# A change to a kernel

A Trainium2 kernel in raw Bass. Each change is traced through the code before it is run; then its result is given, and at the end why.

## The inputs

From the reference program:

~~~python
D_MODEL = 1024
BATCH = 1
SEQ = 1024
DEPTH = 1
N_META = 16
WINDOW = 128
BLOCK = 128
PREFIX = BLOCK
PAD_FRONT = PREFIX - N_META
ATT_HEADS = 8
ATT_KV_HEADS = 2
ATT_HEAD_DIM = 64
ATT_GROUP = ATT_HEADS // ATT_KV_HEADS
ATT_Q = ATT_HEADS * ATT_HEAD_DIM
ATT_KV = ATT_KV_HEADS * ATT_HEAD_DIM
DN_HEADS = 4
DN_HEAD_DIM = 128
DN_W = DN_HEADS * DN_HEAD_DIM
DN_CHUNK = 64
CONV_WIDTH = 4
D_FF = -(-8 * D_MODEL // (3 * 256)) * 256
RMS_EPS = 1e-6
IN_SIZES = (ATT_Q, ATT_KV, ATT_KV, DN_W, DN_W, DN_W, DN_W, DN_HEADS, DN_HEADS, D_MODEL, D_MODEL)
IN_WIDTH = ATT_Q + 2 * ATT_KV + 4 * DN_W + 2 * DN_HEADS + 2 * D_MODEL
kernel_name = "hybrid_swa_sink_gated_deltanet_parallel"
_drawn_inputs = setup_inputs
def setup_inputs(seed: int = 0) -> dict:
    key = jax.random.key(seed)
    ks = jax.random.split(key, 20)
    f32 = jnp.float32
    nrm = lambda k, shape, scale: jax.random.normal(k, shape, f32) * scale
    gain = lambda k, shape: 1.0 + 0.02 * jax.random.normal(k, shape, f32)
    dt = jnp.exp(jax.random.uniform(ks[5], (DEPTH, DN_HEADS), f32, jnp.log(1e-3), jnp.log(1e-1)))
    return {
        "x": nrm(ks[0], (BATCH, SEQ, D_MODEL), 1.0),
        "meta_tokens": nrm(ks[1], (N_META, D_MODEL), 1.0),
        "w_in": nrm(ks[2], (DEPTH, D_MODEL, IN_WIDTH), D_MODEL ** -0.5),
        "b_in": nrm(ks[3], (DEPTH, IN_WIDTH), 0.02),
        "conv_w": nrm(ks[4], (DEPTH, CONV_WIDTH, 3 * DN_W), CONV_WIDTH ** -0.5),
        "a_log": jnp.log(jax.random.uniform(ks[6], (DEPTH, DN_HEADS), f32, 1.0, 16.0)),
        "dt_bias": dt + jnp.log(-jnp.expm1(-dt)),
        "dn_norm_w": gain(ks[7], (DEPTH, DN_HEAD_DIM)),
        "att_sinks": nrm(ks[8], (DEPTH, ATT_HEADS), 1.0),
        "w_att_out": nrm(ks[9], (DEPTH, ATT_Q, D_MODEL), ATT_Q ** -0.5),
        "w_dn_out": nrm(ks[10], (DEPTH, DN_W, D_MODEL), DN_W ** -0.5),
        "w_out": nrm(ks[11], (DEPTH, D_MODEL, D_MODEL), D_MODEL ** -0.5),
        "norm_mix_pre": gain(ks[12], (DEPTH, D_MODEL)),
        "norm_mix_post": gain(ks[13], (DEPTH, D_MODEL)),
        "norm_ffn_pre": gain(ks[14], (DEPTH, D_MODEL)),
        "norm_ffn_post": gain(ks[15], (DEPTH, D_MODEL)),
        "w_ffn_in": nrm(ks[16], (DEPTH, D_MODEL, 2 * D_FF), D_MODEL ** -0.5),
        "w_ffn_out": nrm(ks[17], (DEPTH, D_FF, D_MODEL), D_FF ** -0.5),
    }
def setup_inputs(seed=0):
    import zlib
    import numpy as np
    out = dict(_drawn_inputs(seed))
    spreads = {}
    factors = {'dn_norm_w': 3.496,
     'att_sinks': 8.0,
     'norm_mix_post': 3.344,
     'norm_ffn_pre': 3.471,
     'norm_ffn_post': 4.973}
    for name, (base, spread) in spreads.items():
        noise = np.random.default_rng([zlib.crc32(name.encode()), seed]).standard_normal(out[name].shape)
        drawn = base * np.exp(spread * noise) if base else spread * noise
        out[name] = __import__('jax').numpy.asarray(drawn.astype(out[name].dtype))
    for name, factor in factors.items():
        out[name] = (out[name] * factor).astype(out[name].dtype)
    return out
~~~

## The kernel

This version passes the check below. Parts that the changes do not touch are left out, as marked.

~~~python
import concourse.bass as bass
from concourse import mybir
import numpy as np
F32 = mybir.dt.float32
F32R = mybir.dt.float32r
ACT = mybir.ActivationFunctionType
ALU = mybir.AluOpType
AX = mybir.AxisListType
P = 128
D = 1024
KT = D // P
TOK = 1024
NT = TOK // P
META = 16
LW = META + TOK
HALF = 512
# ... lines 17 to 20 left out
HD = 64
GRP = 4
Q0, K0, V0, DN0, DZ0, DAB0, G0 = 0, 512, 640, 768, 2304, 2816, 2824
N_KV, N_Q, N_DN, N_DZ, N_G, N_MERGE, N_OUT, N_FF = 0, 2, 6, 18, 22, 38, 46, 54
FF_GROUPS = [8, 8, 6]
R_BIAS, R_BG, R_PRE, R_POST, R_FPRE, R_FPOST, R_DNW, R_CONV = 0, 22, 38, 46, 54, 62, 70, 71
# ... lines 27 to 47 left out
def filled(op, c):
# ... lines 49 to 54 left out
    done = len(ops_in(0, lane)) + len(ops_in(1, lane))
# ... lines 56 to 58 left out
def build(nc, x, meta, w_in, b_in, conv_w, a_log, dt_bias, dn_norm_w, att_sinks, w_att, w_dn, w_out,
# ... lines 60 to 72 left out
    def region(start, size):
        cur = [start]
        def take(name, shape, dt=F32):
            n = 4 * int(np.prod(shape[1:]))
            t = at(name, shape, dt, cur[0])
            cur[0] += (n + 31) // 32 * 32
            assert cur[0] <= start + size, (name, cur[0] - start, size)
            return t
        return take
    raw = keep("w_raw", [P, 2, KT, P])
    whi = keep("w_hi", [P, 2, KT, P], F32R)
    wlo = keep("w_lo", [P, 2, KT, P], F32R)
    ident = keep("ident", [P, P])
    upper = keep("upper_ones", [P, P])
    ones = keep("ones", [P, P])
# ... lines 88 to 92 left out
    params = keep("params", [P, P])
# ... lines 94 to 109 left out
    R0 = top[0]
    R1 = R0 + 2 * KT * LW * 4
    R2 = R1 + 65536
# ... lines 113 to 115 left out
    take = region(R0, R1 - R0)
    h_hi = take("h_hi", [P, KT, LW], F32R)
    h_lo = take("h_lo", [P, KT, LW], F32R)
    take = region(R1, R2 - R1)
# ... lines 120 to 130 left out
    take = region(R2, R3 - R2)
# ... lines 132 to 135 left out
    take = region(R3, end - R3)
    xsq = take("x_square", [P, 2, D])
    take = region(R2 - 4 * NT * D, 4 * NT * D)
    xin = take("x_in", [P, NT, D])
    take = region(R2, R3 - R2)
# ... lines 141 to 143 left out
    take = region(R3, end - R3)
    sqc = take("qk_squares", [P, 2, LW])
    take = region(R0, R1 - R0)
# ... lines 147 to 155 left out
    take = region(R3, end - R3)
    buf.update({k: take("b_" + k, [P, DH, P]) for k in ("TT1", "attT1", "vb1", "kd1")})
    take = region(R2, R3 - R2)
    ya = take("y_att", [P, GRP, TOK])
    yd = take("y_dn", [P, DH, TOK])
    take = region(R0, R1 - R0)
    y_hi = take("y_hi", [P, KT, TOK], F32R)
    y_lo = take("y_lo", [P, KT, TOK], F32R)
    take = region(R1, R2 - R1)
    m_hi = take("m_hi", [P, KT, TOK], F32R)
    m_lo = take("m_lo", [P, KT, TOK], F32R)
    take = region(R2, R3 - R2)
    gin = take("gates_in", [P, 2, 2, TOK])
    mt = take("merge_parts", [P, 2, TOK])
# ... lines 170 to 184 stand in the diff
    facc = take("ffn_sum", [P, KT, TOK])
# ... lines 186 to 192 stand in the diff
    AS, APB = 0, 2
    def sem(name):
        return nc.alloc_semaphore(name)
    raw_in = [sem("raw_in0"), sem("raw_in1")]
    w_hi, w_lo = sem("w_hi"), sem("w_lo")
    mm_done = sem("mm_done")
    evac = [sem("evac0"), sem("evac1")]
    x_in = [sem("x_in0"), sem("x_in1")]
    x_sum, x_rs, x_nrm, x_tr, x_wt, x_hi, x_lo = (sem("x_sum"), sem("x_rs"), sem("x_nrm"), sem("x_tr"), sem("x_wt"),
                                                  sem("x_hi"), sem("x_lo"))
    par_in, par_tr, par_ok, wd_in, wd_h, wd_l = (sem("par_in"), sem("par_tr"), sem("par_ok"), sem("wd_in"),
                                                 sem("wd_h"), sem("wd_l"))
    consts, bc_in = sem("consts"), sem("bc_in")
    conv_in, conv_ok, silu_ok = sem("conv_in"), sem("conv_ok"), sem("silu_ok")
    dz_ok, gz_ok = sem("dz_ok"), sem("gz_ok")
    stored = [sem("stored0"), sem("stored1")]
    dab_mm, dab_add, dab_act, dab_g, cum_mm, cols_ok = (sem("dab_mm"), sem("dab_add"), sem("dab_act"), sem("dab_g"),
                                                        sem("cum_mm"), sem("cols_ok"))
    full = [sem("lane0_full"), sem("lane1_full"), sem("lane2_full")]
    free = [sem("lane0_read"), sem("lane1_read"), sem("lane2_read")]
    s_full, s_free, p_full, p_free = sem("score_full"), sem("score_read"), sem("probT_full"), sem("probT_read")
    qkv_in = [sem("qkv_in0"), sem("qkv_in1")]
    qk_sq, qk_sum, norm_ok, col_ok = sem("qk_sq"), sem("qk_sum"), sem("norm_ok"), sem("col_ok")
    sq_ok, rr_ok, a1_ok, a2_ok, dt_ok, dl_ok, dlb_ok, de_ok, m1_ok, w1_ok, dn_ok = (
        sem("sq_ok"), sem("rr_ok"), sem("a1_ok"), sem("a2_ok"), sem("dt_ok"), sem("dl_ok"), sem("dlb_ok"),
        sem("de_ok"), sem("m1_ok"), sem("w1_ok"), sem("dn_ok"))
    o_ok, osq_ok, ored_ok, of_ok, on_ok = sem("o_ok"), sem("osq_ok"), sem("ored_ok"), sem("of_ok"), sem("on_ok")
    win_ok, sc_ok, nm_ok, ex_ok, rec_ok, pr_ok = (sem("win_ok"), sem("sc_ok"), sem("nm_ok"), sem("ex_ok"),
                                                  sem("rec_ok"), sem("pr_ok"))
# ... lines 222 to 235 stand in the diff
        if isinstance(value, int) and value <= 0:
            return
        eng.wait_ge(s, value)
    def settle(eng):
        eng.wait_ge(consts, 1)
    def steps(eng, first, last, body, peel=0):
        for n in range(first, first + peel):
            body(n, n // 2, n % 2)
        s = first + peel
        if s == last:
            return
        assert (last - s) % 2 == 0
        if last - s == 2:
            for n in (s, s + 1):
                body(n, n // 2, n % 2)
            return
        with eng.Fori(0, (last - s) // 2) as i:
            for u in (0, 1):
                body(i * 2 + (s + u), i + (s + u) // 2, (s + u) % 2)
# ... lines 255 to 259 left out
    def delta_bank(op):
        return ps[:, 5 + lane_of(op), :].rearrange("p (h c) -> p h c", h=DH)
    def banks(b, n=2):
        return ps[:, b:b + n, :].rearrange("p a b -> p (a b)")
    def split_hi(n1, m1, u1):
        wait(nc.scalar, raw_in[u1], (m1 + 1) * 48)
        wait(nc.scalar, mm_done, n1 - 1)
        nc.scalar.activation(whi[:, u1], raw[:, u1], ACT.Copy).then_inc(w_hi, 1)
    def split_lo(n1, m1, u1):
        wait(nc.vector, w_hi, n1 + 1)
# ... lines 270 to 289 stand in the diff
    @block.sync
    def _(sp):
        sp.dma_start(xmeta[:], meta).then_inc(x_in[0], 16)
        sp.dma_start(xin[:, 0, :], x[0:P, :]).then_inc(x_in[1], 16)
        bq = b_in[Q0:Q0 + 512].rearrange("(g j c) -> g j c", g=2, c=HD)
        sp.dma_start(prow[0:GRP, 0:HD], bq[0]).then_inc(par_in, 16)
        sp.dma_start(prow[0:GRP, HD:P], bq[1]).then_inc(par_in, 16)
        for dst, cnt, src in ((GRP, 18, b_in[K0:DAB0]), (R_BG, 16, b_in[G0:G0 + 2048]), (R_PRE, 8, n_pre),
                              (R_POST, 8, n_post), (R_FPRE, 8, f_pre), (R_FPOST, 8, f_post), (R_DNW, 1, dn_norm_w),
                              (R_CONV, 48, conv_w.rearrange("k c -> (k c)"))):
            sp.dma_start(prow[dst:dst + cnt, :], src.rearrange("(t p) -> t p", p=P)).then_inc(par_in, 16)
        def load(n, m, u, pieces):
            wait(sp, w_lo, n - 1)
            for dst, src in pieces:
                sp.dma_start(dst, src).then_inc(raw_in[u], 48 // len(pieces))
# ... lines 305 to 308 left out
        def q_w2(n, m, u):
            j = n - N_Q
            wait(sp, w_lo, n - 1)
# ... lines 312 to 319 left out
        def merge_w(n, m, u):
            wait(sp, w_lo, n - 1)
            c = (n - N_MERGE) * P
            for g in range(2):
                src = w_att[g * GRP * HD:(g + 1) * GRP * HD, bass.ds(c, P)].rearrange("(j p) c -> p j c", p=HD)
                sp.dma_start(raw[g * HD:(g + 1) * HD, u, 0:4, :], src).then_inc(raw_in[u], 16)
# ... lines 326 to 329 left out
        def x_load(t, m, u):
            sp.wait_ge(x_in[u], m * 16)
            sp.dma_start(xin[:, bass.ds(t - 1, 1), :].rearrange("p a c -> p (a c)"),
                         x[bass.ds((t - 1) * P, P), :]).then_inc(x_in[u], 16)
# ... lines 334 to 336 left out
        for dst, src in ((dab_b, b_in[DAB0:DAB0 + 8]), (dtb, dt_bias), (alog, a_log), (sink, att_sinks)):
            sp.dma_start(dst[:], src.rearrange("(a c) -> a c", a=1).to_broadcast([P, src.shape[0]])).then_inc(bc_in, 16)
# ... lines 339 to 343 left out
        def store_qkv(j, parity):
            sp.wait_ge(silu_ok, j + 1)
            sp.dma_start(qkv_d[bass.ds(j, 1)].rearrange("a p c -> p (a c)"), cs[:, parity, :]).then_inc(stored[parity], 16)
# ... lines 347 to 369 left out
        sp.wait_ge(mm_done, N_MERGE)
# ... lines 371 to 373 left out
        def chunk_load(c, m, u):
            if isinstance(c, int) and c == 2:
                sp.wait_ge(full[lane_of("dS")], filled("dS", 0))
            elif not (isinstance(c, int) and c == 1):
                wait(sp, full[lane_of("P1")], filled("P1", c - 2))
# ... lines 379 to 399 left out
        sp.wait_ge(mm_done, N_OUT)
        sp.dma_start(xtok[:], x.rearrange("(t p) d -> p t d", p=P)).then_inc(xt_in, 16)
        steps(sp, N_OUT + 2, N_FF, out_w)
        def ffn_weights(n0, s0, sz):
# ... lines 404 to 406 left out
            def out_w2(n, m, u):
                load(n, m, u, [(raw[:, u, 0:sz, :],
                                w_fo[s0 * P:(s0 + sz) * P, bass.ds((n - n0 - 2 * sz) * P, P)]
                                .rearrange("(k p) c -> p k c", p=P))])
            return in_w, out_w2
        n0 = N_FF
        for gi, sz in enumerate(FF_GROUPS):
            in_w, out_w2 = ffn_weights(n0, sum(FF_GROUPS[:gi]), sz)
            if gi == 0:
                in_w(n0, n0 // 2, 0)
                in_w(n0 + 1, n0 // 2, 1)
                sp.wait_ge(x2_ok, KT)
                sp.dma_start(x2_d.rearrange("t p c -> p t c"), oT[:]).then_inc(x2_st, 16)
                steps(sp, n0 + 2, n0 + 2 * sz, in_w)
            else:
                steps(sp, n0, n0 + 2 * sz, in_w)
            steps(sp, n0 + 2 * sz, n0 + 2 * sz + KT, out_w2)
            n0 += 2 * sz + KT
# ... lines 425 to 436 stand in the diff
        g.memset(ones[:], 1.0)
        g.memset(half[:], -0.5)
        g.memset(small[:, 4:5], 1.0 / D)
        g.memset(band[:], 0.0)
        g.memset(mask_up[:], 0.0)
        g.memset(mask_low[:], 0.0)
        g.memset(ident[:], 0.0)
        g.memset(upper[:], 1.0)
        g.memset(blocks16[:], 1.0)
# ... lines 446 to 449 left out
        g.affine_select(out=ident[:], in_=ident[:], compare_op=ALU.not_equal, fill=1.0, base=0,
                        pattern=[[-1, P]], channel_multiplier=1).then_inc(consts, 1)
        g.affine_select(out=upper[:], in_=upper[:], compare_op=ALU.is_ge, fill=0.0, base=0,
# ... lines 453 to 463 left out
        g.affine_select(out=band[:, META:META + P], in_=band[:, META:META + P], compare_op=ALU.is_gt, fill=NEG,
                        base=0, pattern=[[1, P]], channel_multiplier=-1)
        g.affine_select(out=band[:, META + P:], in_=band[:, META + P:], compare_op=ALU.is_ge, fill=NEG,
                        base=0, pattern=[[-1, P]], channel_multiplier=1)
# ... lines 468 to 481 left out
        def x_low(t, u, c, w=P):
            pool.wait_ge(x_hi, t + 1)
            g.tensor_tensor(h_lo[:, :, bass.ds(c, w)], xw[:, u, 0:KT * w].rearrange("p (k c) -> p k c", k=KT),
                            h_hi[:, :, bass.ds(c, w)].bitcast(F32), ALU.subtract).then_inc(x_lo, 1)
# ... lines 486 to 499 left out
        def qk_square(j, m, u):
# ... lines 501 to 503 left out
            g.tensor_tensor(sqc[:, u, :], cs[:, u, :], cs[:, u, :], ALU.mult).then_inc(qk_sq, 1)
        steps(pool, 0, 2 * DH, qk_square, peel=2)
        pool.wait_ge(dz_ok, DH)
        g.tensor_scalar(gz[:], gz[:], params[:, R_DNW:R_DNW + 1], None, ALU.mult).then_inc(gz_ok, 1)
# ... lines 508 to 528 left out
        def lower(c, L=P):
            pool.wait_ge(dn_ok, c + 1)
            g.tensor_tensor(buf["En"][0:L, :, 0:L], buf["t1"][0:L, :, 0:L], buf["Dn"][0:L, :, 0:L],
                            ALU.subtract).then_inc(de_ok, 1)
        def plus_one(dst, src, c, signal, L=P):
            pool.wait_ge(free[lane_of(src)], filled(src, c))
            g.tensor_tensor(buf[dst][0:L, :, 0:L], buf[src][0:L, :, 0:L],
                            ident[0:L, 0:L].unsqueeze(1).to_broadcast([L, DH, L]), ALU.add).then_inc(signal, 1)
        def out_norm(c, u):
# ... lines 538 to 546 left out
            g.tensor_tensor(buf["on"][:], buf["op"][:], OF.unsqueeze(2).to_broadcast([P, DH, P]),
                            ALU.mult).then_inc(on_ok, 1)
        def windows(c, u, first=False):
# ... lines 550 to 553 left out
            g.tensor_copy(qblk[:, u], aq[:, :, bass.ds((c - 1) * P, P)]).then_inc(win_ok, 1)
        def probs(c, i):
            pool.wait_ge(rec_ok, (c - 1) * 4 + (i + 1))
            pb = prob[:, i % 2]
            g.tensor_tensor(pb, pb, small[:, 56 + 2 * (i % 2):58 + 2 * (i % 2)].unsqueeze(2)
                            .to_broadcast([P, 2, META + 2 * P]), ALU.mult).then_inc(pr_ok, 1)
# ... lines 560 to 581 left out
                plus_one("M1", "DnT", 0, m1_ok, META)
        pool.wait_ge(s_free, 1)
        pool.wait_ge(p_free, 1)
        for u in range(2):
            g.tensor_copy(kwin[:, u, 0:META], ak[:, P - META:P])
        windows(1, 1, True)
        mixer_steps(pool, mixer, last_scan)
        def merge_add(n, m, u):
            pool.wait_ge(evac[u], m + 1)
# ... lines 591 to 614 stand in the diff
            def hidden_lo(j, m, u, done=done, n0=n0):
                pool.wait_ge(u_h, j + (done + 1))
                g.tensor_tensor(u_lo[:, bass.ds(j, 1), :].rearrange("p a c -> p (a c)"), up[:],
                                u_hi[:, bass.ds(j, 1), :].rearrange("p a c -> p (a c)").bitcast(F32),
                                ALU.subtract).then_inc(u_l, 1)
# ... lines 620 to 626 stand in the diff
        a = nc.scalar
        def x_square(t, m, u):
            act.wait_ge(x_in[u], (m + 1) * 16)
            if not (isinstance(t, int) and t < 2):
                act.wait_ge(x_rs, t - 1)
            if isinstance(t, int) and t == 0:
                src, w = xmeta[:], META
            else:
                src, w = xin[:, bass.ds(t - 1, 1), :].rearrange("p a c -> p (a c)"), P
            settle(act)
            a.activation(xsq[0:w, u, :], src, ACT.Square, accum_out=small[0:w, u:u + 1]).then_inc(x_sum, 1)
        def x_high(t, u, c, w=P):
            act.wait_ge(x_wt, t + 1)
            settle(act)
            a.activation(h_hi[:, :, bass.ds(c, w)], xw[:, u, 0:KT * w].rearrange("p (k c) -> p k c", k=KT),
                         ACT.Copy).then_inc(x_hi, 1)
# ... lines 643 to 655 left out
        a.activation(wd_hi[:], wd_raw[:], ACT.Copy).then_inc(wd_h, 1)
        def bias(base, j):
            return params[:, bass.ds(j + base, 1)]
        def kv_out(n, m, u):
            split_hi(*after(n, m, u))
            act.wait_ge(mm_done, n + 1)
            dst = (ak, av)[n]
            a.activation(dst[:, P:], banks(4 * u), ACT.Identity, bias=params[:, GRP + n:GRP + n + 1])
            a.activation(dst[:, P - META:P], ps[:, 4 * u + 2, 0:META], ACT.Identity,
                         bias=params[:, GRP + n:GRP + n + 1]).then_inc(evac[u], 1)
        kv_out(0, 0, 0)
        kv_out(1, 0, 1)
        def q_out(n, m, u):
            split_hi(*after(n, m, u))
            act.wait_ge(mm_done, n + 1)
            settle(act)
            a.activation(aq[:, bass.ds(n - N_Q, 1), :].rearrange("p a c -> p (a c)"), banks(4 * u), ACT.Identity,
                         bias=bias(0, n - N_Q)).then_inc(evac[u], 1)
        steps(act, N_Q, N_DN, q_out)
        def silu_conv(j, parity):
# ... lines 676 to 682 left out
            a.activation(cs[:, parity, :], cv[:, parity, :], ACT.Silu).then_inc(silu_ok, 1)
# ... lines 684 to 686 left out
        def dn_out(n, m, u):
# ... lines 688 to 692 left out
            act.wait_ge(mm_done, n + 1)
# ... lines 694 to 696 left out
            a.activation(rawc[:, u, 3:3 + META], ps[:, 4 * u + 2, 0:META], ACT.Identity, bias=b).then_inc(evac[u], 1)
# ... lines 698 to 701 left out
        def dz_out(n, m, u):
# ... lines 703 to 706 left out
            act.wait_ge(mm_done, n + 1)
            a.activation(gz[:, n - N_DZ, :], banks(4 * u), ACT.Silu, bias=bias(R_BIAS, n - N_DZ + 18)).then_inc(dz_ok, 1)
# ... lines 709 to 737 left out
        def copy_of(op, c, L=P, dst=None):
            lane = lane_of(op)
            act.wait_ge(full[lane], filled(op, c))
            a.activation(buf[dst or op][0:L, :, 0:L], delta_bank(op)[0:L, :, 0:L], ACT.Copy).then_inc(free[lane], 1)
# ... lines 742 to 753 left out
        def probs_T(c, kv):
            act.wait_ge(p_full, (c - 1) * 2 + (kv + 2))
            a.activation(pt[0:META, 0, :], ps[0:META, APB, :], ACT.Copy)
            a.activation(pt[:, 1:3, :], ps[:, APB + 1:APB + 3, :], ACT.Copy).then_inc(p_free, 1)
        def att_out(c, kv):
            act.wait_ge(s_full, att_filled(f"O{kv}", c))
            settle(act)
            a.activation(ya[kv * HD:(kv + 1) * HD, :, bass.ds((c - 1) * P, P)],
                         ps[kv * HD:(kv + 1) * HD, AS, :].rearrange("p (j c) -> p j c", j=GRP),
                         ACT.Copy).then_inc(s_free, 1)
# ... lines 764 to 767 left out
        a.activation(buf["vn"][0:META], delta_bank("VN")[0:META], ACT.Copy).then_inc(free[lane_of("VN")], 1)
# ... lines 769 to 800 left out
        def last_scan(c, u):
            copy_of("VN", c, dst="vn")
            out_squares(c)
        mixer_steps(act, mixer, last_scan)
        act.wait_ge(full[lane_of("oT")], filled("oT", NT))
        act.wait_ge(s_free, att_filled("O1", NT))
        a.activation(y_hi[:, 0:4, :], ya[:], ACT.Copy).then_inc(y_h, 1)
        act.wait_ge(free[lane_of("oT")], filled("oT", NT))
        a.activation(y_hi[:, 4:8, :], yd[:], ACT.Copy).then_inc(y_h, 1)
        def merge_hi(n, m, u):
            split_hi(*after(n, m, u))
            act.wait_ge(mrg, n - N_MERGE + 1)
            settle(act)
# ... lines 814 to 850 stand in the diff
                    settle(act)
                    a.activation(u_hi[:, bass.ds(j, 1), :].rearrange("p a c -> p (a c)"), up[:],
                                 ACT.Copy).then_inc(u_h, 1)
            steps(act, n0, n0 + 2 * sz, gate, peel=2)
# ... lines 855 to 876 stand in the diff
        dve.wait_ge(par_tr, 1)
        v.tensor_copy(params[:, 0:NROWS], ps[:, 3, 0:NROWS]).then_inc(par_ok, 1)
        v.drain()
        def x_norm(t, u):
            dve.wait_ge(x_rs, t + 1)
            if isinstance(t, int) and t == 0:
                src, w = xmeta[:], META
            else:
                src, w = xin[:, bass.ds(t - 1, 1), :].rearrange("p a c -> p (a c)"), P
            v.tensor_scalar(xn[0:w, u, :], src, small[0:w, 6 + u:7 + u], None, ALU.mult).then_inc(x_nrm, 1)
        def x_weight(t, u, w=P):
            dve.wait_ge(x_tr, t + 1)
            if not (isinstance(t, int) and t < 2):
                dve.wait_ge(x_lo, t - 1)
            v.tensor_tensor(xw[:, u, 0:KT * w].rearrange("p (k c) -> p k c", k=KT),
                            banks(4 + 2 * u)[:, 0:KT * w].rearrange("p (k c) -> p k c", k=KT),
                            params[:, R_PRE:R_PRE + KT].unsqueeze(2).to_broadcast([P, KT, w]),
                            ALU.mult).then_inc(x_wt, 1)
# ... lines 895 to 911 left out
        v.tensor_tensor(wd_lo[:], wd_raw[:], wd_hi[:].bitcast(F32), ALU.subtract).then_inc(wd_l, 1)
# ... lines 913 to 915 left out
        def conv(n, m, u):
            split_lo(*after(n, m, u))
            j = n - N_DN
            dve.wait_ge(evac[u], m + 1)
# ... lines 920 to 928 left out
        steps(dve, N_DN, N_DZ, conv, peel=2)
# ... lines 930 to 933 left out
        v.tensor_tensor(dabx[:], ps[:, 3, 0:8 * (NT + 1)].rearrange("p (t c) -> p t c", c=8),
                        dab_b[:].unsqueeze(1).to_broadcast([P, NT + 1, 8]), ALU.add).then_inc(dab_add, 1)
        dve.wait_ge(qk_sum, 2 * DH)
        v.tensor_scalar(rr[:].rearrange("p t c -> p (t c)"), ps[:, 7, 0:8 * (NT + 1)], EPS, None,
                        ALU.add).then_inc(norm_ok, 1)
# ... lines 939 to 948 left out
        v.tensor_tensor(cols[:, :, 0:4], dabx[:, :, 0:4], tiny[:, 52:56].unsqueeze(1).to_broadcast([P, NT + 1, 4]),
                        ALU.mult).then_inc(dab_g, 1)
# ... lines 951 to 957 left out
        v.tensor_tensor(cols[:, :, 8:12], cols[:, :, 24:28], cols[:, :, 4:8], ALU.subtract).then_inc(cols_ok, 1)
# ... lines 959 to 1048 left out
            evac_of("oT", c, lambda b: v.tensor_tensor(yd[:, :, bass.ds((c - 1) * P, P)], b,
                                                       gz[:, :, bass.ds((c - 1) * P, P)], ALU.mult))
        def scores(c, i):
# ... lines 1052 to 1056 left out
            v.tensor_tensor(pb, ps[:, AS:AS + 2, 0:META + 2 * P],
                            mask[:].unsqueeze(1).to_broadcast([P, 2, META + 2 * P]), ALU.add).then_inc(s_free, 1)
# ... lines 1059 to 1066 left out
            v.tensor_tensor(tiny[:, 58 + 4 * s:60 + 4 * s], sink[:, kh:kh + 2], t0, ALU.subtract).then_inc(nm_ok, 1)
# ... lines 1068 to 1121 left out
        for i, src in enumerate((ya, yd)):
            dve.wait_ge(y_h, i + 1)
            v.tensor_tensor(y_lo[:, 4 * i:4 * i + 4, :], src[:], y_hi[:, 4 * i:4 * i + 4, :].bitcast(F32),
                            ALU.subtract).then_inc(y_l, 1)
        def merge_mul(n, m, u):
            split_lo(*after(n, m, u))
            v.drain()
            dve.wait_ge(mm_done, n + 1)
            dve.wait_ge(gate_in[u], (m - N_MERGE // 2 + 1) * 32)
            v.tensor_tensor(mt[:, 0, :], banks(4 * u), gin[:, u, 0, :], ALU.mult)
            v.tensor_tensor(mt[:, 1, :], banks(4 * u + 2), gin[:, u, 1, :], ALU.mult).then_inc(evac[u], 1)
            dve.wait_ge(m_h, n - N_MERGE + 1)
            v.tensor_tensor(m_lo[:, bass.ds(n - N_MERGE, 1), :].rearrange("p a c -> p (a c)"), mt[:, 0, :],
                            m_hi[:, bass.ds(n - N_MERGE, 1), :].rearrange("p a c -> p (a c)").bitcast(F32),
# ... lines 1136 to 1174 stand in the diff
                if split:
                    split_lo(*after(n, m, u))
                dve.wait_ge(mm_done, n + 1)
                dst = facc[:, bass.ds(n - n1, 1), :].rearrange("p a c -> p (a c)")
                if gi == 0:
                    if isinstance(n, int) and n == n1:
                        dve.wait_ge(x2_st, 16)
                    last = v.tensor_copy(dst, banks(4 * u))
                else:
                    last = v.tensor_tensor(dst, dst, banks(4 * u), ALU.add)
                last.then_inc(evac[u], 1)
                if gi == 2:
                    v.drain().then_inc(fa_ok, 1)
            if gi == 0:
                steps(dve, n1, n1 + KT, down, peel=2)
            elif gi == 1:
                v.drain()
                steps(dve, n1, n1 + KT, down)
            else:
                v.drain()
                steps(dve, n1, n1 + KT - 2, down)
                down(n1 + KT - 2, (n1 + KT - 2) // 2, 0)
# ... lines 1197 to 1209 stand in the diff
        pe.wait_ge(par_in, 160)
        TR(ps[:, 3, 0:NROWS], prow[0:NROWS, :], ident[0:NROWS, 0:NROWS]).then_inc(par_tr, 1)
        def x_tile(t, m, u, w=P):
            pe.wait_ge(x_nrm, t + 1)
            if not (isinstance(t, int) and t < 2):
                pe.wait_ge(x_wt, t - 1)
            for k in range(KT):
                last = TR(banks(4 + 2 * u)[:, k * w:(k + 1) * w], xn[0:w, u, k * P:(k + 1) * P], ident[0:w, 0:w])
            last.then_inc(x_tr, 1)
        x_tile(0, 0, 0, META)
        steps(pe, 1, NT + 1, x_tile, peel=2)
        pe.wait_ge(x_lo, NT + 1)
        for n in range(2):
            dense(n, 0, n, h_hi, h_lo, META, meta_cols=True).then_inc(mm_done, 1)
        steps(pe, N_Q, N_DN, lambda n, m, u: dense(n, m, u, h_hi, h_lo, META).then_inc(mm_done, 1))
        def conv_in_mm(n, m, u):
            dense(n, m, u, h_hi, h_lo, META, meta_cols=True).then_inc(mm_done, 1)
# ... lines 1227 to 1245 left out
        plain = lambda n, m, u: dense(n, m, u, h_hi, h_lo, META).then_inc(mm_done, 1)
# ... lines 1247 to 1253 left out
        MM(ps[:, 3, 128:128 + 4], ones[0:META, :], cols[0:META, 0, 0:4], start=True, stop=True).then_inc(cum_mm, 1)
        steps(pe, N_G + 2, N_MERGE, plain)
        for u in range(2):
            pe.wait_ge(evac[u], N_MERGE // 2)
# ... lines 1258 to 1260 left out
        TR(ps[0:META, APB, 0:P], av[:, P - META:P], ident[:]).then_inc(p_full, 1)
        def fill(op, c, L, make, *waits):
            lane = lane_of(op)
            pe.wait_ge(free[lane], filled(op, c) - 1) if not (isinstance(c, int) and filled(op, c) == 1) else None
# ... lines 1265 to 1272 left out
        def own(op, c, u, L=P, *waits):
            q = lambda t: qkv[:, u, t, 0:L]
            X = lambda k, h: buf[k][0:L, h, 0:L]
            bank = lambda h: delta_bank(op)[0:L, h, 0:L]
# ... lines 1277 to 1406 left out
        def last_scan(c, u):
            scan_of("KS", c, u, ready("TT", c))
            scan_of("P1", c, u)
            scan_of("VN", c, u, ready("KS", c))
            scan_of("dS", c, u, ready("VN", c))
            scan_of("P2", c, u)
            scan_of("oT", c, u, (on_ok, c))
        mixer_steps(pe, mixer, last_scan)
        pe.wait_ge(y_l, 2)
        def merge(n, m, u):
            wait(pe, w_lo, n + 1)
            wait(pe, evac[u], m)
# ... lines 1419 to 1468 stand in the diff
def kernel(**inputs):
    import numpy as _np
    import concourse.bacc as _bacc
    from concourse import mybir as _mybir
    from concourse.bass_utils import run_bass_kernel_spmd as _run
    nc = _bacc.Bacc("TRN2", target_bir_lowering=False, num_devices=1)
    arrays, args = {}, []
    for name in _INS:
        a = _np.ascontiguousarray(inputs[name])
# ... lines 1478 to 1481 left out
    result = nc.dram_tensor("out_0", (1, TOK, D), _mybir.dt.float32, kind="ExternalOutput").ap()
# ... lines 1483 to 1485 left out
~~~

## The check

Each version is built for the chip and then run in the instruction-level simulator with its race detector on. The run must end, and the outputs must be finite and agree with the reference within bounds. A version can fail by a data race, a semaphore race, a deadlock, NaN or inf, wrong values, a read of memory that it has not written, or a refusal by the build. The simulator fills memory that was never written with NaN and refuses most reads of bytes that still belong to an earlier tile.

## Change 1, to the kernel above

~~~diff
--- before.py
+++ after.py
@@ -170,15 +170,14 @@
     take = region(R2, R3 - R2)
     oT = take("o_T", [P, KT, TOK])
     take = region(R3, end - R3)
-    sqt = take("square", [P, TOK])
-    acc = take("square_sum", [P, TOK])
+    sqt = take("square", [P, 2, TOK])
     rb = take("rms_bc", [P, TOK])
     take = region(R0, R1 - R0)
     xtok = take("x_tokens", [P, NT, D])
-    take = region(R0, R1 - R0)
+    take = region(R1, R2 - R1)
     f_hi = take("f_hi", [P, KT, TOK], F32R)
     f_lo = take("f_lo", [P, KT, TOK], F32R)
-    take = region(R1, R2 - R1)
+    take = region(R0, R1 - R0)
     u_hi = take("u_hi", [P, KT, TOK], F32R)
     u_lo = take("u_lo", [P, KT, TOK], F32R)
     take = region(R2, R3 - R2)
@@ -186,7 +185,7 @@
     take = region(R3, end - R3)
     sg = take("silu_gate", [P, TOK])
     up = take("hidden", [P, TOK])
-    take = region(R0, R1 - R0)
+    take = region(R1, R2 - R1)
     x2b = take("x2_back", [P, KT, TOK])
     otile = take("out_tile", [P, 4, D])
     ps = nc.alloc_psum_tensor("ps", [P, 8, HALF], F32)
@@ -222,14 +221,16 @@
     pcopy = sem("pcopy")
     y_h, y_l, gate_in = sem("y_h"), sem("y_l"), [sem("gate_in0"), sem("gate_in1")]
     mrg, m_h, m_l = sem("mrg"), sem("m_h"), sem("m_l")
-    o_sq, o_acc, xt_in = sem("o_sq"), sem("o_acc"), sem("xt_in")
+    o_sq, o_sum, xt_in = sem("o_sq"), sem("o_sum"), sem("xt_in")
     n_mm, n_add, n_pow, n_dg, n_bc, n_rb = (sem("n_mm"), sem("n_add"), sem("n_pow"), sem("n_dg"), sem("n_bc"),
                                             sem("n_rb"))
     xt_ps, x2_ok, x2_st, fw, f_h, f_l = (sem("xt_ps"), sem("x2_ok"), sem("x2_st"), sem("fw"), sem("f_h"),
                                          sem("f_l"))
+    gr_ok = sem("gr_ok")
     sg_ok, up_ok, u_h, u_l = sem("sg_ok"), sem("up_ok"), sem("u_h"), sem("u_l")
-    fa_ok, x2_back, x3_ok, ot_ps, ot_ok, out_st = (sem("fa_ok"), sem("x2_back"), sem("x3_ok"), sem("ot_ps"),
-                                                   sem("ot_ok"), [sem("out_st0"), sem("out_st1")])
+    fa_ok, x2_back, x3_ok = sem("fa_ok"), sem("x2_back"), sem("x3_ok")
+    ot_ps, ot_ok = [sem("ot_ps0"), sem("ot_ps1")], [sem("ot_ok0"), sem("ot_ok1")]
+    out_st = [sem(f"out_st{i}") for i in range(4)]
     TR = nc.tensor.transpose
     MM = nc.tensor.matmul
     def wait(eng, s, value):
@@ -270,20 +271,28 @@
         nc.vector.tensor_tensor(wlo[:, u1], raw[:, u1], whi[:, u1].bitcast(F32), ALU.subtract).then_inc(w_lo, 1)
     def after(n, m, u):
         return (n + 1, m + u, 1 - u)
-    def dense(n, m, u, hi, lo, c0, nk=KT, meta_cols=False, ks=None, bank=0):
+    def dense(n, m, u, hi, lo, c0, nk=KT, meta_cols=False, ks=None, bank=0, arrive=None):
         if ks is None:
             wait(nc.tensor, w_lo, n + 1)
             wait(nc.tensor, evac[u], m)
             ks = list(range(nk))
-        last = None
         groups = [(4 * u + bank + b, c0 + b * HALF, HALF) for b in range(2)]
         if meta_cols:
             groups.append((4 * u + 2, 0, META))
-        for b, c, w in groups:
+        def chunk(k, b, c, w):
+            for i, (a, mv) in enumerate(((whi, hi), (whi, lo), (wlo, hi))):
+                last = MM(ps[:, b, 0:w], a[:, u, k, :], mv[:, k, c:c + w],
+                          start=(k == ks[0] and i == 0), stop=(k == ks[-1] and i == 2))
+            return last
+        if arrive:
             for k in ks:
-                for i, (a, mv) in enumerate(((whi, hi), (whi, lo), (wlo, hi))):
-                    last = MM(ps[:, b, 0:w], a[:, u, k, :], mv[:, k, c:c + w],
-                              start=(k == ks[0] and i == 0), stop=(k == ks[-1] and i == 2))
+                arrive(k)
+                for b, c, w in groups:
+                    last = chunk(k, b, c, w)
+        else:
+            for b, c, w in groups:
+                for k in ks:
+                    last = chunk(k, b, c, w)
         return last
     block = nc.Block()
     block.__enter__()
@@ -425,12 +434,11 @@
         sp.wait_ge(x2_st, 16)
         sp.wait_ge(mm_done, n0 - KT)
         sp.dma_start(x2b[:], x2_d.rearrange("t p c -> p t c")).then_inc(x2_back, 16)
-        def out_store(t, m, u):
-            sp.wait_ge(ot_ok, t + 1)
-            sp.dma_start(out[bass.ds(t * P, P), :], otile[:, u, :]).then_inc(out_st[u], 16)
-        steps(sp, 0, NT, out_store)
-        for u in range(2):
-            sp.wait_ge(out_st[u], 16 * (NT // 2))
+        for t in range(NT):
+            sp.wait_ge(ot_ok[t % 2], t // 2 + 1)
+            sp.dma_start(out[t * P:(t + 1) * P, :], otile[:, t % 4, :]).then_inc(out_st[t % 4], 16)
+        for u in range(4):
+            sp.wait_ge(out_st[u], 16 * (NT // 4))
     @block.gpsimd
     def _(pool):
         g = nc.gpsimd
@@ -591,24 +599,11 @@
             wait(pool, m_l, n - N_MERGE)
             g.tensor_tensor(mt[:, 0, :], mt[:, 0, :], mt[:, 1, :], ALU.add).then_inc(mrg, 1)
         steps(pool, N_MERGE, N_OUT, merge_add, peel=2)
-        def sum_squares(base, count):
-            for k in range(count):
-                pool.wait_ge(o_sq, base + k + 1)
-                if k == 0:
-                    g.tensor_copy(acc[:], sqt[:]).then_inc(o_acc, 1)
-                else:
-                    g.drain()
-                    g.tensor_tensor(acc[:], acc[:], sqt[:], ALU.add).then_inc(o_acc, 1)
         def rms_pow(r):
             pool.wait_ge(n_add, r)
             g.tensor_tensor(small[:, 0:8], small[:, 8:16], half[:].to_broadcast([P, 8]), ALU.pow).then_inc(n_pow, 1)
-        sum_squares(0, KT)
         rms_pow(1)
-        sum_squares(KT, KT)
         rms_pow(2)
-        for k in range(KT):
-            pool.wait_ge(f_h, k + 1)
-            g.tensor_tensor(f_lo[:, k, :], [sg, up][k % 2][:], f_hi[:, k, :].bitcast(F32), ALU.subtract).then_inc(f_l, 1)
         n0 = N_FF
         done = 0
         for sz in FF_GROUPS:
@@ -620,7 +615,6 @@
             steps(pool, 0, sz, hidden_lo)
             done += sz
             n0 += 2 * sz + KT
-        sum_squares(2 * KT, KT)
         rms_pow(3)
     @block.scalar
     def _(act):
@@ -814,37 +808,33 @@
             a.activation(m_hi[:, bass.ds(n - N_MERGE, 1), :].rearrange("p a c -> p (a c)"), mt[:, 0, :],
                          ACT.Copy).then_inc(m_h, 1)
         steps(act, N_MERGE, N_OUT, merge_hi, peel=0)
-        def square(src, idx):
+        def square(src, idx, u, signal=True):
             settle(act)
-            wait(act, o_acc, idx)
-            a.activation(sqt[:], src, ACT.Square).then_inc(o_sq, 1)
+            wait(act, o_sum, idx - 1)
+            a.activation(sqt[:, u, :], src, ACT.Square).then_inc(o_sq, 1)
         def out_evac(n, m, u):
             split_hi(*after(n, m, u))
             act.wait_ge(mm_done, n + 1)
             if isinstance(n, int) and n == N_OUT:
                 act.wait_ge(m_l, KT)
-            settle(act)
-            dst = oT[:, bass.ds(n - N_OUT, 1), :].rearrange("p a c -> p (a c)")
-            a.activation(dst, banks(4 * u), ACT.Copy).then_inc(evac[u], 1)
-            a.drain()
-            square(dst, n - N_OUT)
+            square(banks(4 * u), n - N_OUT, u)
+            a.activation(oT[:, bass.ds(n - N_OUT, 1), :].rearrange("p a c -> p (a c)"), banks(4 * u),
+                         ACT.Copy).then_inc(evac[u], 1)
         steps(act, N_OUT, N_FF, out_evac, peel=2)
+        split_hi(*after(N_FF, N_FF // 2, 0))
         for k in range(KT):
             act.wait_ge(x2_ok, k + 1)
-            square(oT[:, k, :], KT + k)
-        for k in range(KT):
-            act.wait_ge(fw, k + 1)
-            a.activation(f_hi[:, k, :], [sg, up][k % 2][:], ACT.Copy).then_inc(f_h, 1)
+            a.activation(f_hi[:, k, :], oT[:, k, :], ACT.Copy, scale=params[:, R_FPRE + k:R_FPRE + k + 1]
+                         ).then_inc(f_h, 1)
+            square(oT[:, k, :], KT + k, k % 2)
         n0, done = N_FF, 0
         for gi, sz in enumerate(FF_GROUPS):
             def gate(n, m, u, n0=n0, done=done):
-                split_hi(*after(n, m, u))
+                if not (isinstance(n, int) and n == N_FF):
+                    split_hi(*after(n, m, u))
                 if u == 0:
-                    act.wait_ge(mm_done, n + 1)
-                    act.wait_ge(f_l, KT)
-                    wait(act, up_ok, m - n0 // 2 + done)
-                    a.activation(sg[:], banks(0), ACT.Silu).then_inc(sg_ok, 1)
-                    a.drain().then_inc(evac[0], 1)
+                    act.wait_ge(gr_ok, m - n0 // 2 + (done + 1))
+                    a.activation(sg[:], sg[:], ACT.Silu).then_inc(sg_ok, 1)
                 else:
                     j = m - n0 // 2
                     act.wait_ge(up_ok, j + (done + 1))
@@ -855,22 +845,30 @@
             n1 = n0 + 2 * sz
             def only_split(n, m, u):
                 split_hi(*after(n, m, u))
+            def split_square(n, m, u, n1=n1):
+                if not (isinstance(n, int) and n == n1 + KT - 1):
+                    split_hi(*after(n, m, u))
+                if not (isinstance(n, int) and n == n1):
+                    k = n - n1 - 1
+                    act.wait_ge(fa_ok, k + 1)
+                    square(facc[:, bass.ds(k, 1), :].rearrange("p a c -> p (a c)"), k + 2 * KT, 1 - u)
             if gi < 2:
                 steps(act, n1, n1 + KT, only_split)
             else:
-                steps(act, n1, n1 + KT - 2, only_split)
-                only_split(n1 + KT - 2, (n1 + KT - 2) // 2, 0)
+                steps(act, n1, n1 + KT - 2, split_square, peel=2)
+                for n in (n1 + KT - 2, n1 + KT - 1):
+                    split_square(n, n // 2, n % 2)
+                act.wait_ge(fa_ok, KT)
+                square(facc[:, KT - 1, :], 3 * KT - 1, 1)
             done += sz
             n0 = n1 + KT
-        for k in range(KT):
-            act.wait_ge(fa_ok, k + 1)
-            square(facc[:, k, :], 2 * KT + k)
-        def out_copy(t, m, u):
-            act.wait_ge(ot_ps, t + 1)
-            if not (isinstance(t, int) and t < 2):
-                act.wait_ge(out_st[u], m * 16)
-            a.activation(otile[:, u, :], banks(2 * u), ACT.Copy).then_inc(ot_ok, 1)
-        steps(act, 0, NT, out_copy, peel=2)
+        for t in range(NT):
+            if t >= NT // 2 and t % 2:
+                continue
+            act.wait_ge(ot_ps[t % 2], t // 2 + 1)
+            if t >= 4:
+                act.wait_ge(out_st[t % 4], t // 4 * 16)
+            a.activation(otile[:, t % 4, :], banks(2 * (t % 4)), ACT.Copy).then_inc(ot_ok[t % 2], 1)
     @block.vector
     def _(dve):
         v = nc.vector
@@ -1136,39 +1134,52 @@
                             ALU.subtract).then_inc(m_l, 1)
         steps(dve, N_MERGE, N_OUT, merge_mul)
         steps(dve, N_OUT, N_FF, lambda n, m, u: split_lo(*after(n, m, u)))
-        def rms(r):
+        def rms(r, b0):
             dve.wait_ge(n_mm, r)
             v.tensor_scalar(small[:, 8:16], ps[:, 7, 0:8], 1.0 / D, EPS, ALU.mult, ALU.add).then_inc(n_add, 1)
             dve.wait_ge(n_pow, r)
-            v.tensor_tensor(sqt[:].rearrange("p (t c) -> p t c", c=P), ident[:].unsqueeze(1).to_broadcast([P, NT, P]),
+            v.tensor_tensor(sqt[:, 0, :].rearrange("p (t c) -> p t c", c=P),
+                            ident[:].unsqueeze(1).to_broadcast([P, NT, P]),
                             small[:, 0:8].unsqueeze(2).to_broadcast([P, NT, P]), ALU.mult).then_inc(n_dg, 1)
             dve.wait_ge(n_bc, r)
-            v.tensor_copy(rb[:], banks(5)).then_inc(n_rb, 1)
+            v.tensor_copy(rb[:], banks(b0)).then_inc(n_rb, 1)
             v.drain()
-        rms(1)
-        for k in range(KT):
+        rms(1, 4)
+        def f_low(k):
+            dve.wait_ge(f_h, k + 1)
+            v.scalar_tensor_tensor(f_lo[:, k, :], oT[:, k, :], params[:, R_FPRE + k:R_FPRE + k + 1],
+                                   f_hi[:, k, :].bitcast(F32), ALU.mult, ALU.subtract).then_inc(f_l, 1)
+        def weighted(k):
             v.scalar_tensor_tensor(oT[:, k, :], oT[:, k, :], params[:, R_POST + k:R_POST + k + 1], rb[:],
                                    ALU.mult, ALU.mult)
+        split_lo(*after(N_FF, N_FF // 2, 0))
+        weighted(0)
+        for k in range(KT):
+            v.drain()
             dve.wait_ge(xt_ps, k + 1)
+            v.tensor_tensor(oT[:, k, :], oT[:, k, :], banks(2), ALU.add).then_inc(x2_ok, 1)
+            if k + 1 < KT:
+                weighted(k + 1)
             v.drain()
-            v.tensor_tensor(oT[:, k, :], oT[:, k, :], banks(2 * (k % 2)), ALU.add).then_inc(x2_ok, 1)
-        rms(2)
-        for k in range(KT):
-            if k >= 2:
-                dve.wait_ge(f_l, k - 1)
-            v.scalar_tensor_tensor([sg, up][k % 2][:], oT[:, k, :], params[:, R_FPRE + k:R_FPRE + k + 1], rb[:],
-                                   ALU.mult, ALU.mult).then_inc(fw, 1)
+            f_low(k)
+        rms(2, 2)
         n0, done = N_FF, 0
         for gi, sz in enumerate(FF_GROUPS):
             def prod(n, m, u, n0=n0, done=done):
-                split_lo(*after(n, m, u))
-                if u == 1:
-                    j = m - n0 // 2
-                    dve.wait_ge(mm_done, n + 1)
+                if not (isinstance(n, int) and n == N_FF):
+                    split_lo(*after(n, m, u))
+                v.drain()
+                j = m - n0 // 2
+                dve.wait_ge(mm_done, n + 1)
+                if u == 0:
+                    v.tensor_tensor(sg[:], banks(0), rb[:], ALU.mult).then_inc(gr_ok, 1)
+                    v.drain().then_inc(evac[0], 1)
+                else:
+                    wait(dve, u_l, j + done)
+                    v.tensor_tensor(up[:], banks(4), rb[:], ALU.mult).then_inc(evac[1], 1)
+                    v.drain()
                     dve.wait_ge(sg_ok, j + (done + 1))
-                    wait(dve, u_l, j + done)
-                    v.tensor_tensor(up[:], banks(4), sg[:], ALU.mult).then_inc(up_ok, 1)
-                    v.drain().then_inc(evac[1], 1)
+                    v.tensor_tensor(up[:], up[:], sg[:], ALU.mult).then_inc(up_ok, 1)
             steps(dve, n0, n0 + 2 * sz, prod, peel=2)
             n1 = n0 + 2 * sz
             def down(n, m, u, n1=n1, gi=gi, split=True):
@@ -1197,13 +1208,21 @@
                 down(n1 + KT - 1, (n1 + KT - 1) // 2, 1, split=False)
             done += sz
             n0 = n1 + KT
-        rms(3)
+        rms(3, 4)
         dve.wait_ge(x2_back, 16)
-        for k in range(KT):
-            v.scalar_tensor_tensor(facc[:, k, :], facc[:, k, :], params[:, R_FPOST + k:R_FPOST + k + 1], rb[:],
-                                   ALU.mult, ALU.mult)
+        for b in range(2):
+            half_of = slice(b * HALF, (b + 1) * HALF)
+            for k in range(KT):
+                v.scalar_tensor_tensor(facc[:, k, half_of], facc[:, k, half_of],
+                                       params[:, R_FPOST + k:R_FPOST + k + 1], rb[:, half_of], ALU.mult, ALU.mult)
             v.drain()
-            v.tensor_tensor(facc[:, k, :], facc[:, k, :], x2b[:, k, :], ALU.add).then_inc(x3_ok, 1)
+            for k in range(KT):
+                last = v.tensor_tensor(facc[:, k, half_of], facc[:, k, half_of], x2b[:, k, half_of], ALU.add)
+            last.then_inc(x3_ok, 1)
+        for t in range(NT // 2 + 1, NT, 2):
+            dve.wait_ge(ot_ps[1], t // 2 + 1)
+            dve.wait_ge(out_st[t % 4], 16)
+            v.tensor_copy(otile[:, t % 4, :], banks(2 * (t % 4))).then_inc(ot_ok[1], 1)
     @block.tensor
     def _(pe):
         pe.wait_ge(consts, 1)
@@ -1419,50 +1438,84 @@
             dense(n, m, u, y_hi, y_lo, 0, ks=range(0, 4), bank=0)
             dense(n, m, u, y_hi, y_lo, 0, ks=range(4, 8), bank=2).then_inc(mm_done, 1)
         steps(pe, N_MERGE, N_OUT, merge)
-        pe.wait_ge(m_l, KT)
-        steps(pe, N_OUT, N_FF, lambda n, m, u: dense(n, m, u, m_hi, m_lo, 0).then_inc(mm_done, 1))
-        def rms(r, slot_tiles):
-            for u in range(2):
-                pe.wait_ge(evac[u], slot_tiles)
-            pe.wait_ge(o_acc, r * KT)
+        def sums(base, k, u, first=False, last=False):
+            pe.wait_ge(o_sq, k + (base + 1))
             for t in range(NT):
-                last = MM(ps[:, 7, t:t + 1], acc[:, t * P:(t + 1) * P], ones[:, 0:1], start=True, stop=True)
-            last.then_inc(n_mm, 1)
+                mm = MM(ps[:, 7, t:t + 1], sqt[:, u, t * P:(t + 1) * P], ones[:, 0:1], start=first and t == 0,
+                        stop=last and t == NT - 1)
+            mm.then_inc(o_sum, 1)
+            return mm
+        def out_tile(n, m, u):
+            first = isinstance(n, int) and n == N_OUT
+            arrive = (lambda k: pe.wait_ge(m_l, k + 1)) if first else None
+            dense(n, m, u, m_hi, m_lo, 0, arrive=arrive).then_inc(mm_done, 1)
+            if not first:
+                sums(0, n - N_OUT - 1, 1 - u, first=isinstance(n, int) and n == N_OUT + 1)
+        steps(pe, N_OUT, N_FF, out_tile, peel=2)
+        sums(0, KT - 1, 1, last=True)
+        pe.drain().then_inc(n_mm, 1)
+        def rms_rows(r, b0):
             pe.wait_ge(n_dg, r)
             for b in range(2):
-                last = MM(ps[:, 5 + b, :], ones[:], sqt[:, b * HALF:(b + 1) * HALF], start=True, stop=True)
+                last = MM(ps[:, b0 + b, :], ones[:], sqt[:, 0, b * HALF:(b + 1) * HALF], start=True, stop=True)
             last.then_inc(n_bc, 1)
-        rms(1, N_FF // 2)
+        def residual(k):
+            if k:
+                pe.wait_ge(x2_ok, k)
+            for t in range(NT):
+                last = TR(banks(2)[:, t * P:(t + 1) * P], xtok[:, t, k * P:(k + 1) * P], ident[:])
+            last.then_inc(xt_ps, 1)
         pe.wait_ge(xt_in, 16)
+        residual(0)
+        for u in range(2):
+            pe.wait_ge(evac[u], N_FF // 2)
+        rms_rows(1, 4)
+        for u in range(2):
+            pe.wait_ge(w_lo, N_FF + 1 + u)
+        pe.wait_ge(n_rb, 1)
         for k in range(KT):
-            if k >= 2:
-                pe.wait_ge(x2_ok, k - 1)
-            for t in range(NT):
-                last = TR(banks(2 * (k % 2))[:, t * P:(t + 1) * P], xtok[:, t, k * P:(k + 1) * P], ident[:])
-            last.then_inc(xt_ps, 1)
-        rms(2, N_FF // 2)
-        pe.wait_ge(f_l, KT)
+            if k + 1 < KT:
+                residual(k + 1)
+            sums(KT, k, k % 2, first=(k == 0), last=(k == KT - 1))
+            pe.wait_ge(f_l, k + 1)
+            for u in range(2):
+                for b in range(2):
+                    for i, (a, mv) in enumerate(((whi, f_hi), (whi, f_lo), (wlo, f_hi))):
+                        last = MM(ps[:, 4 * u + b, :], a[:, u, k, :], mv[:, k, b * HALF:(b + 1) * HALF],
+                                  start=(k == 0 and i == 0), stop=(k == KT - 1 and i == 2))
+                if k == KT - 1:
+                    last.then_inc(mm_done, 1)
+        pe.drain().then_inc(n_mm, 1)
         pe.wait_ge(x2_ok, KT)
-        pe.wait_ge(n_rb, 2)
+        rms_rows(2, 2)
         n0, done = N_FF, 0
         for gi, sz in enumerate(FF_GROUPS):
-            steps(pe, n0, n0 + 2 * sz, lambda n, m, u: dense(n, m, u, f_hi, f_lo, 0).then_inc(mm_done, 1))
+            steps(pe, n0 + 2 * (gi == 0), n0 + 2 * sz,
+                  lambda n, m, u: dense(n, m, u, f_hi, f_lo, 0).then_inc(mm_done, 1))
+            n1 = n0 + 2 * sz
+            def down(n, m, u, n1=n1, gi=gi, sz=sz, done=done):
+                arrive = (lambda k: pe.wait_ge(u_l, done + k + 1)) if isinstance(n, int) and n == n1 else None
+                dense(n, m, u, u_hi, u_lo, 0, nk=sz, arrive=arrive).then_inc(mm_done, 1)
+                if gi == 2 and not (isinstance(n, int) and n < n1 + 2):
+                    sums(2 * KT, n - n1 - 2, u, first=isinstance(n, int) and n == n1 + 2)
+            steps(pe, n1, n1 + KT, down, peel=4)
             done += sz
-            pe.wait_ge(u_l, done)
-            n1 = n0 + 2 * sz
-            steps(pe, n1, n1 + KT, lambda n, m, u: dense(n, m, u, u_hi, u_lo, 0, nk=sz).then_inc(mm_done, 1))
             n0 = n1 + KT
-        rms(3, n0 // 2)
+        sums(2 * KT, KT - 2, 0)
+        sums(2 * KT, KT - 1, 1, last=True)
+        pe.drain().then_inc(n_mm, 1)
+        for u in range(2):
+            pe.wait_ge(evac[u], n0 // 2)
+        rms_rows(3, 4)
         pe.wait_ge(n_rb, 3)
-        pe.wait_ge(x3_ok, KT)
-        def out_T(t, m, u):
-            if not (isinstance(t, int) and t < 2):
-                pe.wait_ge(ot_ok, t - 1)
+        for t in range(NT):
+            if t % (NT // 2) == 0:
+                pe.wait_ge(x3_ok, 1 + t // (NT // 2))
+            if t >= 4:
+                pe.wait_ge(ot_ok[t % 2], t // 2 - 1)
             for k in range(KT):
-                last = TR(banks(2 * u)[:, k * P:(k + 1) * P], facc[:, k, t * P:(t + 1) * P], ident[:])
-            last.then_inc(ot_ps, 1)
-        for t in range(NT):
-            out_T(t, t // 2, t % 2)
+                last = TR(banks(2 * (t % 4))[:, k * P:(k + 1) * P], facc[:, k, t * P:(t + 1) * P], ident[:])
+            last.then_inc(ot_ps[t % 2], 1)
     block.__exit__(None, None, None)
 _INS = ["x", "meta_tokens", "w_in", "b_in", "conv_w", "a_log", "dt_bias", "dn_norm_w", "att_sinks", "w_att_out",
         "w_dn_out", "w_out", "norm_mix_pre", "norm_mix_post", "norm_ffn_pre", "norm_ffn_post", "w_ffn_in", "w_ffn_out"]
~~~

### Trace

1. Hunks in order.
- Layout: `sqt` becomes `[P, 2, TOK]` and `acc` goes. f_hi/f_lo, x2b and otile move to R1; u_hi/u_lo move to R0.
- Semaphores: `o_sum`, `gr_ok`, pairs `ot_ps` and `ot_ok`, four `out_st`.
- `dense` gains `arrive` (k outermost).
- SP: out stores unrolled over four slots.
- Pool: square sums and f_lo removed.
- ACT: squares from PSUM, f_hi from oT, in-place Silu, squares inside the last down phase, output copies except t=5, 7.
- DVE: `rms(r, b0)`, f_low, rb applied after the input matmuls, output in halves, copies for t=5, 7.
- PE: `sums` into bank 7, interleaved first two FFN tiles, out transposes over four bank pairs.

2. Layout. sqt takes 8192 bytes, as sqt plus acc did, so rb stays at R3+8192. sg is R3..+4096 (slot 0) and up is the next 4096 (slot 1). f_hi+f_lo = 65536 fill R1 exactly; u_hi+u_lo = 65536 fit R0's 66560; x2b+otile = 49152 fit R1. Who still uses the old bytes? m_hi/m_lo are last read by tile 53, and f_hi is first written after `x2_ok` 1, which follows n_mm 1 from a PE drain. xtok's last transpose precedes x2_ok 8, before any u_hi. x2b waits `mm_done` n0-KT = 114, after the last f_hi/f_lo matmul (n=113). Closed.

3. Bank 7 sums. `start=first and t == 0` clears the bits of the whole bank once. Columns 1..7 then find clear bits and overwrite, and later k add. The Trainium skill's PSUM page gives this as a working idiom for groups on disjoint columns. Merge's last use of bank 7 is n=45. `dense(47)` waits evac[1] >= 23, which n=45 supplies, and the first `sums` follows it. Closed.

4. Out phase. Tile 46 waits w_lo 47 (split_lo(46), done in merge_mul(45)), evac[0] 23, then m_l k+1 per k. m_l does not need this matmul, so no cycle arises. Square idx waits o_sum idx-1, so slot idx%2 has been read by sums idx-2. Is oT complete when DVE runs `weighted`? The Copy follows the square, so n_mm 1 does not cover it. PE then waits `evac[u], N_FF // 2` = 27 on both before `rms_rows(1, 4)`, and DVE waits n_bc. Closed by that wait.

5. Interleaved residual. DVE: weighted(0), drain, wait xt_ps 1, add with banks 2,3, x2_ok 1, weighted(1), drain, f_low(0) waiting f_h 1. ACT: x2_ok 1, f_hi[0], square 8 (o_sum 7). PE: residual(1) waits x2_ok 1, sums(8,0) waits o_sq 9, then f_l 1 and matmuls to banks 0,1,4,5. At k=7, residual is skipped and both u increment mm_done, giving 56. Banks 4,5 were released by n_rb 1, banks 0,1 by evac[0] 27. Weights: ACT does split_hi(55) before its loop and DVE split_lo(55) before weighted(0). SP loads tile 55 after w_lo 54, before its x2_ok 8 wait. No cycle.
The per-partition scale on the ACT Copy is an operand form the ScalarE page supports, and f_low has SBUF operands only.

6. Square slot 0 after rms(1): DVE's diagonal was read by rms_rows before n_bc, and x2_ok 1 follows. rms_rows(2,2) waits x2_ok 8, after the last read of banks 2,3. Closed.

7. Gate and up. n=54: DVE writes sg from banks 0,1 times rb, gr_ok 1, drain gives evac[0] 28; ACT Silu in place, sg_ok 1. n=55: split_lo(56) needs split_hi(56), which ACT issues in gate(55) after the Silu. up is written after u_l >= j+done, a drain precedes the product, and up_ok releases u_hi. The last trip of the first group, n=70-1, has j=7: u_l 7. sg is rewritten only by DVE after its own product, with a drain between. rb was written before the first prod. Closed.

8. Last group: n0=102, n1=114. Tile 114 waits u_l up to 22, so up is free before fa_ok 1. ACT at 115 squares k=0 into slot 0; PE at 116 sums k=0, slot 0. At 121, ACT squares k=6 in slot 0 and PE sums k=5 in slot 1. The tail handles k=6 and k=7. ACT issues split_hi(n+1) before waiting on fa_ok, so DVE's down(n) is not blocked. o_sum reaches 24. Then evac 61 on both parities, which n up to 121 gives. Closed.

9. Output halves: x3_ok 1 covers tokens 0..511, needed by t=0..3; x3_ok 2 covers t=4..7. Second-half writes do not touch the columns t=0..3 read. Closed.

10. Output copies. PE: `pe.wait_ge(ot_ok[t % 2], t // 2 - 1)`: t=4 waits ot_ok[0] 1, t=5 waits ot_ok[1] 1, t=6 waits ot_ok[0] 2, t=7 waits ot_ok[1] 2. Who increments? ot_ok[0]: ACT at t=0,2,4,6, one engine in order. ot_ok[1]: ACT at t=1,3 and DVE at t=5,7.
Can DVE's t=5 increment come before ACT's t=3? DVE t=5 waits `ot_ps[1]` >= 3 and `out_st[1]` >= 16.
- ot_ps[1] 3 is PE's t=5, which needs x3_ok 2, ot_ok[0] 1 and ot_ok[1] 1: ACT copies 0 and 1 only.
- out_st[1] 16 is SP's store of t=1, needing ot_ok[0] 1 and ot_ok[1] 1.
Neither chain includes ACT's copies 2 or 3. ACT could still be in copy 3 when DVE signals t=5.

11. Consequence: ot_ok[1] = 2 can mean {t=1, t=3} or {t=1, t=5}. Two waits use it: SP's `sp.wait_ge(ot_ok[t % 2], t // 2 + 1)` at t=3, which then stores otile slot 3, and PE at t=7, which overwrites banks 6,7 that copy 3 reads. Neither has another wait covering copy 3. The timing usually favours ACT: a store's fixed cost of about 2 µs delays DVE, so the values may well be right. The order is nevertheless not enforced by any semaphore.

12. Other two-producer counts. evac passes from ACT to DVE at 27, and PE waits for 27 on both before the matmuls that lead to DVE's increments. out_st[i] is SP only with each reuse waited: slot 0 at t=4 waits 16. ot_ps is PE only. These close.

13. Weighing: layout, accumulation, split order and handoffs close. The one open place is ot_ok[1], shared by ACT and DVE with unordered increments at t=3 and t=5 and waits for 2 that either satisfies. The data race on banks 6,7 and otile slot 3 would follow from that ambiguity. The forecast is a semaphore race, reported in the output tail; the remaining doubt is whether the checker objects when the observed order is the favourable one.

Verdict before the run: it fails with a semaphore race (chance of passing: 17 in 100).

### Result

The version failed with a semaphore race.

~~~text
SemaphoreRace: DVE (I-3962) increments semaphore 209:ot_ok1 from 2 to 3 and is not ordered after SP (I-710)'s wait for it >= 2, which can be met by Activation (I-2559) (incremented it to 2) and also by this update: on hardware the wait may pass after either.
~~~

## Trying a fix

Steps 10 and 11 found this fault: `ot_ok1` (209) has two unordered producers. DVE's update from 2 to 3 is the t=5 copy; SP's wait for 2 at t=3 counts Activation's t=3 copy. DVE must wait for both Activation increments, which also mends PE's t=7 wait.

~~~diff
--- before.py
+++ after.py
@@ -1220,4 +1220,5 @@
                 last = v.tensor_tensor(facc[:, k, half_of], facc[:, k, half_of], x2b[:, k, half_of], ALU.add)
             last.then_inc(x3_ok, 1)
+        dve.wait_ge(ot_ok[1], 2)
         for t in range(NT // 2 + 1, NT, 2):
             dve.wait_ge(ot_ps[1], t // 2 + 1)
~~~

DVE's increments 3 and 4 now follow Activation's 1 and 2, so a wait for 2 by SP or PE can count only copies t=1 and t=3. Activation reaches copy 3 from PE's t=3 transposes, which need only x3_ok 1, so the new wait closes no cycle. No semaphore or byte is added, and no count changes. The remaining risk is a second fault that the first report hid. Chance of passing: 88 in 100.

The patched version passed the check.

The run confirms that the new wait ends the report and that no second fault shows; the patched version was not run on a chip. The patch cures the fault, PE's t=7 wait included. It gives up DVE's copy t=5 overlapping ACT's copy t=3. The forecast says that PE's t=3 transposes "need only x3_ok 1": `pe.wait_ge(n_rb, 3)` stands before them too, but DVE raises both before the new wait.

## Why change 1 failed

The rule is that of a wait for at least a count: an increment that it did not count is safe when it is ordered after the wait, or after the increments that the wait counted. The copy t=5 had neither order; the added wait supplies the second.

In the kernel before the change, ACT alone raised `ot_ok`. A chip could be harmed if ACT fell behind: SP could store slot 3 unfilled, and PE's t=7 could overwrite the banks that copy 3 reads (not run).

The trace in hindsight. Step 10 decided it: neither of DVE's waits at t=5 reaches ACT's copy 3. Step 7 has one slip: "sg is rewritten only by DVE" overlooks `a.activation(sg[:], sg[:], ACT.Silu)`, an ACT write that the same step mentions earlier; `sg_ok` and the product order it. The result settles step 13's doubt: the checker objected although Activation supplied the 2 in that run. Step 11's second wait, PE's at t=7, is not named by the message.

To carry over. When part of one engine's copies moves to a second engine that raises the same semaphore, list for each waited value every set of increments that can reach it, and check that each later increment is ordered after that wait or after the increments that it counts.
